# A change to a kernel

A Trainium2 kernel in raw Bass. Each change is traced through the code before it is run; then its result is given, and at the end why.

## The inputs

From the reference program:

~~~python
D_MODEL = 1024
BATCH = 1
SEQ = 256
DEPTH = 2
GRID_W = 64
RMS_EPS = 1e-6
LB_FLOOR = 1e-12
MASK_VALUE = -1e30
A_DK = 128
A_DV = A_DK
A_WIDTH = D_MODEL // 2
A_HEADS = A_WIDTH // A_DK
HGRN_CHUNK = 32
B_DH = 64
B_WIDTH = D_MODEL - A_WIDTH
B_HEADS = B_WIDTH // B_DH
NA_KR = 8
NA_KC = 16
C_CONFIGS = ((128, 1), (512, 4), (2048, 16))
C_GROUPS = len(C_CONFIGS)
C_DH = 64
C_WIDTH = D_MODEL // 2
C_HPG = C_WIDTH // C_DH
ATTN_BLOCK = 128
POOL_WINDOWS = (2, 4, 8, 16)
POOL_CH = D_MODEL - C_WIDTH
POOL_GC = POOL_CH // len(POOL_WINDOWS)
D_FF = ((8 * D_MODEL // 3 + 255) // 256) * 256
FFN_CONV = 3
EVEN_IN = 5 * A_WIDTH + 3 * B_WIDTH
ODD_IN = 3 * C_GROUPS * C_WIDTH + POOL_CH
MIX_W = D_MODEL
N_EVEN = (DEPTH + 1) // 2
N_ODD = DEPTH // 2
kernel_name = 'hybrid_hgrn2_natten_dilated_pool_encoder'
F32 = jnp.float32
_drawn_inputs = setup_inputs
def setup_inputs(seed: int = 0) -> dict:
    key = jax.random.key(seed)
    ks = jax.random.split(key, 20)
    nrm = lambda k, shape, s=1.0: s * jax.random.normal(k, shape, F32)
    return {
        'x': nrm(ks[0], (BATCH, SEQ, D_MODEL)),
        'c': nrm(ks[1], (BATCH, D_MODEL)),
        'ada_w': nrm(ks[2], (DEPTH, D_MODEL, 6 * D_MODEL), 0.5 * D_MODEL ** -0.5),
        'ada_b': nrm(ks[3], (DEPTH, 6 * D_MODEL), 0.02),
        'norm_mix_g': 1.0 + nrm(ks[4], (DEPTH, D_MODEL), 0.1),
        'norm_ffn_g': 1.0 + nrm(ks[5], (DEPTH, D_MODEL), 0.1),
        'even_w_in': nrm(ks[6], (N_EVEN, D_MODEL, EVEN_IN), D_MODEL ** -0.5),
        'even_w_out': nrm(ks[7], (N_EVEN, MIX_W, D_MODEL), MIX_W ** -0.5),
        'hgrn_lb_logits': nrm(ks[8], (N_EVEN, A_WIDTH)),
        'hgrn_norm_g': 1.0 + nrm(ks[9], (N_EVEN, A_DV), 0.1),
        'na_rpb': nrm(ks[10], (N_EVEN, B_HEADS, 2 * NA_KR - 1, 2 * NA_KC - 1), 0.1),
        'odd_w_in': nrm(ks[11], (N_ODD, D_MODEL, ODD_IN), D_MODEL ** -0.5),
        'odd_w_out': nrm(ks[12], (N_ODD, MIX_W, D_MODEL), MIX_W ** -0.5),
        'pool_w': nrm(ks[13], (N_ODD, len(POOL_WINDOWS), POOL_GC, POOL_GC), POOL_GC ** -0.5),
        'pool_scale': 1.0 + nrm(ks[14], (N_ODD, POOL_CH), 0.1),
        'ffn_w_up': nrm(ks[15], (DEPTH, D_MODEL, 2 * D_FF), D_MODEL ** -0.5),
        'ffn_conv_w': nrm(ks[16], (DEPTH, FFN_CONV, D_FF), FFN_CONV ** -0.5),
        'ffn_conv_b': nrm(ks[17], (DEPTH, D_FF), 0.02),
        'ffn_w_down': nrm(ks[18], (DEPTH, D_FF, D_MODEL), D_FF ** -0.5),
        'final_norm_g': 1.0 + nrm(ks[19], (D_MODEL,), 0.1),
    }
def setup_inputs(seed=0):
    import zlib
    import numpy as np
    out = dict(_drawn_inputs(seed))
    spreads = {}
    factors = {'hgrn_norm_g': 3.635, 'na_rpb': 8.0, 'pool_scale': 3.041, 'ffn_conv_b': 8.0}
    for name, (base, spread) in spreads.items():
        noise = np.random.default_rng([zlib.crc32(name.encode()), seed]).standard_normal(out[name].shape)
        drawn = base * np.exp(spread * noise) if base else spread * noise
        out[name] = __import__('jax').numpy.asarray(drawn.astype(out[name].dtype))
    for name, factor in factors.items():
        out[name] = (out[name] * factor).astype(out[name].dtype)
    return out
~~~

## The kernel

This version passes the check below. Parts that the changes do not touch are left out, as marked.

~~~python
from contextlib import ExitStack
from functools import partial
import numpy as np
import concourse.bass as bass
from concourse import mybir
ALU = mybir.AluOpType
ACT = mybir.ActivationFunctionType
AX_X = mybir.AxisListType.X
F32 = mybir.dt.float32
F32R = mybir.dt.float32r
I32 = mybir.dt.int32
P = 128
D = 1024
T = 256
KT = D // P
TT = T // P
# ... lines 17 to 20 left out
FT = D_FF // P
GRID_W, NA_KR, NA_KC = 64, 8, 16
NA_HEADS, DH = 8, 64
A_HEADS = 4
# ... lines 25 to 27 left out
SCALE = DH ** -0.5
# ... lines 29 to 32 left out
N_EI, N_EO, N_UP, N_DN, N_OI, N_OO = 16, 4, FT, FT // 2, 20, 4
# ... lines 34 to 41 left out
LEVELS = (1, 2, 4, 8, 16, 32, 64, 128)
GLA_STEPS = 1 + len(LEVELS)
GLA_DONE = 2 * GLA_STEPS - 1
SB = 64
SMALL = 1 + LEVELS.index(SB)
STEPS = 16
PAIRS = STEPS // 2
# ... lines 49 to 53 left out
C_NAT = C_HMEAN + P
# ... lines 55 to 58 left out
C_ALL = C_INV + 4 * T
V_C, V_ADAB = 0, 8
# ... lines 61 to 68 left out
def shape_constants():
# ... lines 70 to 75 left out
    half, b = p // 64, p % 64
# ... lines 77 to 101 left out
def encoder(nc, x, c, ada_w, ada_b, norm_mix_g, norm_ffn_g, even_w_in, even_w_out, hgrn_lb_logits, hgrn_norm_g,
            na_rpb, odd_w_in, odd_w_out, pool_w, pool_scale, ffn_w_up, ffn_conv_w, ffn_conv_b, ffn_w_down,
            final_norm_g, consts_in, out):
    with ExitStack() as ctx:
# ... lines 106 to 115 left out
        def sem(name):
            return ctx.enter_context(nc.semaphore(name))
# ... lines 118 to 125 left out
        consts = sb("consts", [P, C_ALL])
# ... lines 127 to 136 left out
        pstat = sb("pstat", [P, 4, 3, 2])
# ... lines 138 to 144 left out
        K = 1024
# ... lines 146 to 155 left out
        ze = at("ze", [P, N_EI, 512], F32, arena)
        nbias = at("nbias", [P, NA_HEADS, 6, GRID_W], F32, arena + 32 * K)
        ns = at("ns", [P, 4, T], F32, arena + 44 * K)
        npt = at("npt", [P, 2, 2, T], F32, arena + 48 * K)
        diag = at("diag", [P, A_HEADS * TT, SB], F32, arena + 20 * K)
        att = at("att", [P, A_HEADS, TT, T], F32, arena + 32 * K)
        qk = at("qk", [P, 4, A_HEADS * T], F32, arena + 52 * K)
        own_k = at("own_k", [P, A_HEADS * T], F32, h_at + 4 * K)[:]
        o_sq = at("o_sq", [P, A_HEADS * T], F32, arena + 44 * K)[:]
        o_rms = at("o_rms", [P, A_HEADS * T], F32, h_at + 8 * K)[:]
# ... lines 166 to 175 left out
        PADW = T + 16
        pu = at("pu", [P, 4, PADW], F32, arena + 52 * K)
        s2 = at("s2", [P, 4, PADW], F32, arena + 52 * K + 4352)
        s4 = at("s4", [P, 3, PADW], F32, arena + 52 * K + 2 * 4352)
        s8 = at("s8", [P, 2, PADW], F32, arena + 52 * K + 2 * 4352 + 3264)
        pmean = at("pmean", [P, 4, T], F32, arena + 52 * K)
        cs_low = at("cs_low", [P, 2, ROW], F32, arena + 66 * K)
        cs = [cs_low[:, 0, :], cs_low[:, 1, :], mod_acc[:, 3072:3072 + ROW], mod_acc[:, 3072 + ROW:3072 + 2 * ROW]]
        late_raw = at("late_raw", [P, 2, 1024], F32, arena + 52 * K)
        late_home = [ada_raw[:, 0, :], ada_raw[:, 1, :], late_raw[:, 0, :], late_raw[:, 1, :]]
        late_slot = [j % 4 if j < 12 else j % 2 for j in range(24)]
        fin = work[:, 0:KT // 2, :].rearrange("p k t -> p (k t)").rearrange("p (k f) -> p k f", f=P)
        y_tok = at("y_tok", [P, TT, D], F32, arena + 52 * K)
# ... lines 189 to 195 stand in the diff
        qT = ze[:, 0:2, :].rearrange("p u n -> p (u n)")
        fT = [ze[:, 2:4, :].rearrange("p u n -> p (u n)"), ze[:, 4:6, :].rearrange("p u n -> p (u n)")]
        tot = [ze[:, 2:6, :].rearrange("p u n -> p (u n)")]
        tot += [at(f"tot{n}", [P, 2 * A_HEADS * T >> n], F32, h_at + o)[:]
                for n, o in ((1, 0), (2, 12 * K), (3, 14 * K), (4, 15 * K), (5, 15 * K + 512), (6, 15 * K + 768))]
        gT = ze[:, 8:10, :].rearrange("p u n -> p (u n)")
        s_ident, s_const, s_x, s_rows = sem("s_ident"), sem("s_const"), sem("s_x"), sem("s_rows")
        bias_turned, bias_kept = sem("bias_turned"), sem("bias_kept")
        s_bias, s_odd, s_out = sem("s_bias"), sem("s_odd"), sem("s_out")
        first_landed = [sem(f"first_landed{k}") for k in range(KT)]
        w_landed = [sem(f"w_landed{i}") for i in range(RAW)]
        s_hi, s_lo, w_used = sem("s_hi"), sem("s_lo"), sem("w_used")
        ada_landed = [sem(f"ada_landed{i}") for i in range(2)]
        rest_landed = [sem(f"rest_landed{i}") for i in range(2)]
        late_landed = [sem(f"late_landed{i}") for i in range(4)]
        last_landed = [sem(f"last_landed{i}") for i in range(2)]
        ada_used, acc_zeroed, mod_summed, mod_ready = sem("ada_used"), sem("acc_zeroed"), sem("mod_summed"), sem("mod_ready")
        rows_turned, vecs_ready, x_turned, x_ready, cact_ready = (
            sem("rows_turned"), sem("vecs_ready"), sem("x_turned"), sem("x_ready"), sem("cact_ready"))
        gain_ready, norm_sq, norm_sum, rstd_ready, norm_mul, h_hi_ready, h_lo_ready = (
            sem("gain_ready"), sem("norm_sq"), sem("norm_sum"), sem("rstd_ready"), sem("norm_mul"), sem("h_hi_ready"),
            sem("h_lo_ready"))
        rms_ready, gla_rms, rstd_spread = sem("rms_ready"), sem("gla_rms"), sem("rstd_spread")
        sq_added, half_used, sq_summed, fin_ready = sem("sq_added"), sem("half_used"), sem("sq_summed"), sem("fin_ready")
        z_evicted, x_updated, dve_chain = sem("z_evicted"), sem("x_updated"), sem("dve_chain")
# ... lines 221 to 226 stand in the diff
        wrapped = sem("wrapped")
        lb_diff, lb_exp, lb_ready, gate_act, gates_ready, gla_done, diag_taken, att_copied, att_ready = (
            sem("lb_diff"), sem("lb_exp"), sem("lb_ready"), sem("gate_act"), sem("gates_ready"),
            sem("gla_done"), sem("diag_taken"),
            sem("att_copied"), sem("att_ready"))
        gla_out, gla_sq, gla_mean, gla_normed = sem("gla_out"), sem("gla_sq"), sem("gla_mean"), sem("gla_normed")
        own_ready, gla_grown = sem("own_ready"), sem("gla_grown")
        down_summed, mod_gathered, mod_kept = sem("down_summed"), sem("mod_gathered"), sem("mod_kept")
        pool_step, pool_mixed, pool_taken = sem("pool_step"), sem("pool_mixed"), sem("pool_taken")
        y_turned, y_copied = sem("y_turned"), [[sem(f"y_copied{t}{half}") for half in (0, 1)] for t in range(TT)]
        def stream(eng, first, count, unroll, step):
            trips = count // unroll
            if trips > 1:
# ... lines 240 to 247 left out
        def grow(eng, first, side, n, c):
            h, half = LEVELS[n], A_HEADS * T // 2
            to = qk[:, first:first + 2, c * half:(c + 1) * half].rearrange("p a (b two h) -> p a b two h", two=2,
                                                                            h=h)[:, :, :, side, :]
            total = tot[n].rearrange("p (d q) -> p d q", d=2)[:, :, c * half // h:(c + 1) * half // h]
            total = total.rearrange("p d (b two) -> p d b two", two=2)[:, :, :, 1 - side]
            return eng.tensor_tensor(to, to, total.unsqueeze(3).to_broadcast([P, 2, half // (2 * h), h]), ALU.mult)
        def side_of(a, h, side):
            return a.rearrange("p (b two h) -> p b two h", two=2, h=h)[:, :, side, :]
        block = ctx.enter_context(nc.Block())
        @block.sync
        def _(sp):
            sp.dma_start(consts[:, :C_HMEAN], consts_in[:, :C_HMEAN]).then_inc(s_ident, 16)
# ... lines 261 to 275 left out
            def load(i, n, src, halves_of="k"):
# ... lines 277 to 279 left out
                if halves_of == "k":
                    k = src.shape[1]
                    dst = w_raw[:, slot, :].rearrange("p (k n) -> p k n", k=k)
                    for part in (slice(0, k // 2), slice(k // 2, k)):
                        sp.dma_start(dst[:, part, :], src[:, part, :]).then_inc(w_landed[slot], 16)
                else:
                    dst = w_raw[:, slot, :].rearrange("p (k h n) -> p k h n", k=KT, h=2)
                    for h in (0, 1):
                        sp.dma_start(dst[:, :, h, :], src[:, :, h, :]).then_inc(w_landed[slot], 16)
# ... lines 289 to 303 left out
            sp.dma_start(consts[:, C_HMEAN:C_DIST], consts_in[:, C_HMEAN:C_DIST]).then_inc(s_const, 16)
            rpb_rows = 2 * NA_KC - 1
            for rr in (0, 1):
                first = (NA_KR - 1 - 2 - rr) * rpb_rows + NA_KC - 1 - (GRID_W - 1)
                src = bass.AP(na_rpb.tensor, na_rpb.offset + first,
                              [[1, GRID_W], [(2 * NA_KR - 1) * rpb_rows, NA_HEADS], [1, RPB_RUN]])
                sp.dma_start(nflip[rr * GRID_W:(rr + 1) * GRID_W, :, 0:RPB_RUN], src).then_inc(s_bias, 16)
# ... lines 311 to 344 left out
            for half in (0, 1):
                for t in range(TT):
                    cols = slice(half * 512, (half + 1) * 512)
# ... lines 348 to 351 left out
        def _(pool):
            def tile_in(l, k, q, slot, i2, t2):
                pool.wait_ge(ada_used, i2 * 2 + 2 * t2 + slot - 1)
                src = ada_w[l].rearrange("(k p) n -> k p n", p=P)[bass.ds(k, 1), :, q:q + 1024]
# ... lines 356 to 367 left out
            def link(ins):
                done[0] += 1
                ins.then_inc(pool_step, 1)
                pool.wait_ge(pool_step, done[0])
# ... lines 372 to 383 left out
            for h in range(A_HEADS):
                cols = slice(h * T, (h + 1) * T)
                ins = pool.tensor_scalar(qT[:, cols], qT[:, cols], lbt[:, 5, h:h + 1], None, ALU.mult)
            link(ins)
            for d in (0, 1):
                for h in range(A_HEADS):
                    cols = slice(h * T, (h + 1) * T)
# ... lines 391 to 393 left out
            for h in range(A_HEADS):
                cols = slice(h * T, (h + 1) * T)
# ... lines 396 to 442 left out
        def _(act):
            def split_hi(i, n, parts=(0, 1)):
# ... lines 445 to 449 left out
                for half in parts:
                    part = slice(half * UNIT // 2, (half + 1) * UNIT // 2)
                    nc.scalar.activation(w_hi[:, n % SPLIT, part], w_raw[:, n % RAW, part], ACT.Copy).then_inc(s_hi, 1)
# ... lines 453 to 459 left out
            def rms(idx):
                act.wait_ge(norm_sum, idx + 1)
                if idx:
                    to, frm = rcol[:, idx, :], aux[:, 0, 0:TT]
                else:
                    to, frm = rstd[:], aux[:, 0, 0:T]
                nc.scalar.activation(to, frm, ACT.Sqrt, bias=consts[:, C_EPS:C_EPS + 1]).then_inc(rms_ready, 1)
# ... lines 467 to 474 left out
            nc.scalar.activation(vecs[:, 0:V_ALL], aux[:, 0, 0:V_ALL], ACT.Copy).then_inc(vecs_ready, 1)
            act.wait_ge(vecs_ready, 1)
            nc.scalar.activation(cact[:], vecs[:, V_C:V_C + KT], ACT.Silu).then_inc(cact_ready, 1)
            for b in range(4):
                act.wait_ge(x_turned, b + 1)
                nc.scalar.activation(xT[:, 2 * b:2 * b + 2, :].rearrange("p k t -> p (k t)"), big[:, b, :],
                                     ACT.Copy).then_inc(x_ready, 1)
# ... lines 482 to 487 left out
            def in_step(first, zbuf, scale):
                def step(i, n):
                    act.wait_ge(w_used, i * 4 + n + 1)
                    to = zbuf[:, bass.ds(i * 4 + (n - first), 1), :].rearrange("p u n -> p (u n)")
                    nc.scalar.activation(to, acc[:, (n - first) % 2, :], ACT.Copy, scale=scale).then_inc(z_evicted, 1)
# ... lines 493 to 496 left out
            stream(act, EI, 12, 4, in_step(EI, ze, 1.0))
            act.wait_ge(lb_diff, 1)
            nc.scalar.activation(lbt[:, 1, :], lbt[:, 0, :], ACT.Exp).then_inc(lb_exp, 1)
            act.wait_ge(z_evicted, 10)
            for n in range(EI + 12, EI + N_EI):
                in_step(EI, ze, 1.0)(0, n)
                d = n - EI - 12
                if d == 0:
                    act.wait_ge(bias_kept, NA_HEADS)
                if d < 2:
                    nc.scalar.activation(qk[:, 3 * d, :], fT[d], ACT.Sigmoid, scale=-1.0).then_inc(gate_act, 1)
                    act.wait_ge(gate_act, 2 * d + 1)
                    nc.scalar.activation(fT[d], fT[d], ACT.Sigmoid).then_inc(gate_act, 1)
                elif d == 2:
                    nc.scalar.activation(qT, qT, ACT.Silu).then_inc(gate_act, 1)
            def attend_even(p):
# ... lines 513 to 519 stand in the diff
                    split_hi(0, EO, (p - 4,))
                if p in (6, 7):
                    split_hi(0, EO + 1, (p - 6,))
                r = p - 1
                if 0 <= r < PAIRS:
                    act.wait_ge(turned, 2 * r + 2)
                    if r >= 2:
                        act.wait_ge(attended, 2 * r - 2)
                    nc.scalar.activation(npt[:, r % 2].rearrange("p b k -> p (b k)"), aux[:, r % 2, :], ACT.Copy).then_inc(
                        probs_kept, 2)
                r = p - 2
                if r >= 0:
# ... lines 532 to 543 stand in the diff
            flat = att[:].rearrange("p h t n -> p h (t n)")
            for row, col in ((0, SB), (0, 7 * SB), (SB, 0), (SB, 6 * SB)):
                nc.scalar.activation(flat[row:row + SB, :, col:col + SB], big[row:row + SB, :, col:col + SB], ACT.Copy)
            act.wait_ge(gla_done, GLA_DONE)
            nc.scalar.activation(flat[:, 0:2, P:T + P], aux[:, 0, :].rearrange("p (h n) -> p h n", h=2), ACT.Copy).then_inc(att_copied, 1)
            for b in (0, 1):
                act.wait_ge(gla_out, b + 1)
                nc.scalar.activation(work[:, 2 * b:2 * b + 2, :].rearrange("p k t -> p (k t)"), big[:, b, :],
                                     ACT.Copy).then_inc(gla_sq, 1)
                nc.scalar.activation(o_sq[:, b * 512:(b + 1) * 512], big[:, b, :], ACT.Square).then_inc(gla_sq, 1)
            for b in (0, 1):
                act.wait_ge(gla_mean, b + 1)
                nc.scalar.activation(o_rms[:, b * 512:(b + 1) * 512], aux[:, b, :], ACT.Sqrt,
                                     bias=consts[:, C_EPS:C_EPS + 1]).then_inc(gla_rms, 1)
            for b in (0, 1):
                act.wait_ge(gla_normed, b + 1)
                nc.scalar.activation(h_hi[:, 2 * b:2 * b + 2, :], work[:, 2 * b:2 * b + 2, :], ACT.Copy).then_inc(h_hi_ready, 1)
# ... lines 561 to 572 left out
            def ffn(l, first_up, first_down, idx):
                norm(idx, mods[:, l, 24:32])
                def up_step(i, n):
# ... lines 576 to 590 left out
                    nc.scalar.activation(hid_hi[:, bass.ds(i * 4 + u, 1), :].rearrange("p u n -> p (u n)"),
                                         hid[:, a, :], ACT.Copy).then_inc(hid_hi_ready, 1)
# ... lines 593 to 602 left out
            def dilated(s):
                base, r = STEPS, s - 2
                if 0 <= r < STEPS:
                    act.wait_ge(turned, base + r + 1)
                    if r >= 2:
                        act.wait_ge(attended, base + r - 1)
                    nc.scalar.activation(cpt[:, r % 2, :], aux[:, r % 2, 0:ROW], ACT.Copy).then_inc(probs_kept, 1)
                if s < STEPS:
                    act.wait_ge(shifted, base + s + 1)
                    nc.scalar.activation(cs[s % 4], cs[s % 4], ACT.Exp, bias=stat[:, s % 4, 1:2],
                                         accum_out=stat[:, s % 4, 2:3]).then_inc(exp_done, 1)
                if s >= 5 and s % 2:
                    j = (s - 5) // 2
                    act.wait_ge(out_turned, j + 1)
                    nc.scalar.activation(by_residue(work[:, j // 2, :])[:, 2 * (j % 2):2 * (j % 2) + 2, :],
                                         big[:, 3, 0:P].rearrange("p (r b) -> p r b", r=2), ACT.Copy).then_inc(out_placed, 1)
            def odd_step(p):
                n, u, bank = OI + p, ODD[p], acc[:, p % 2, :]
                act.wait_ge(w_used, n + 1)
                if u < 14:
                    nc.scalar.activation(zo[:, u, :], bank, ACT.Copy, scale=SCALE if u < 6 else 1.0).then_inc(z_evicted, 1)
                elif u < 18:
                    for side in (0, 1):
                        lane = slice(64 * side, 64 * side + 64)
# ... lines 627 to 653 left out
            for s in range(BESIDE_ENDS, STEPS + 4):
# ... lines 655 to 659 left out
                if s in (12, STEPS + 3):
                    half = 0 if s == 12 else 1
# ... lines 662 to 675 left out
        def _(dve):
            chained = [0]
            def link(ins):
                chained[0] += 1
                ins.then_inc(dve_chain, 1)
                dve.wait_ge(dve_chain, chained[0])
# ... lines 682 to 700 left out
            def take_mods(e, l, first, count, bank):
                dve.wait_ge(mod_summed, e + 1)
                at = 48 * l + first
                cols = slice(V_ADAB + at, V_ADAB + at + count)
# ... lines 705 to 710 left out
            def reciprocal_rms(idx):
                dve.wait_ge(rms_ready, idx + 1)
                if idx:
                    dve.reciprocal(rcol[:, idx, :], rcol[:, idx, :]).then_inc(rstd_ready, 1)
                    dve.wait_ge(rstd_spread, idx)
                else:
                    dve.reciprocal(rstd[:], rstd[:]).then_inc(rstd_ready, 1)
                    dve.wait_ge(rstd_ready, idx + 1)
            LAG = 2
            def norm(idx, shift, order=lambda a: (a, a)):
# ... lines 721 to 724 left out
                for step in range(KT + LAG):
                    if step < KT:
                        dve.scalar_tensor_tensor(out=order(work[:, step, :])[0], in0=order(xT[:, step, :])[1],
                                                 scalar=gain[:, idx, step:step + 1], in1=order(by_token)[1], op0=ALU.mult,
                                                 op1=ALU.mult).then_inc(norm_mul, 1)
# ... lines 730 to 742 left out
            for k in range(KT):
                dve.wait_ge(first_landed[k], 16)
                if k == 0:
                    dve.tensor_scalar(sums, ada_first[k], cact[:, 0:1], None, ALU.mult).then_inc(ada_used, 1)
                else:
                    dve.wait_ge(ada_used, k)
                    dve.scalar_tensor_tensor(out=sums, in0=ada_first[k], scalar=cact[:, k:k + 1], in1=sums,
                                             op0=ALU.mult, op1=ALU.add).then_inc(ada_used, 1)
# ... lines 751 to 772 left out
            def keep_bias(first, last):
                for b in range(first, last):
                    dve.wait_ge(bias_turned, b + 1)
                    mask = consts[:, C_NAT:C_NAT + GRID_W].unsqueeze(1).to_broadcast([P, 6, GRID_W])
                    dve.tensor_tensor(nbias[:, b], big[:, b % 4, 0:6 * GRID_W].rearrange("p (e c) -> p e c", c=GRID_W), mask,
                                      ALU.add).then_inc(bias_kept, 1)
# ... lines 779 to 782 left out
            keep_bias(0, 4)
            in_step(EI + 10, (12, 13))
            in_step(EI + 11, (14, 15))
            keep_bias(4, NA_HEADS)
            for n, tiles in ((12, (16, 17)), (13, (18,)), (14, (19,)), (15, ())):
                in_step(EI + n, tiles)
            dve.wait_ge(lb_exp, 1)
            link(dve.reciprocal(lbt[:, 2, :], lbt[:, 1, :]))
            link(dve.tensor_tensor(lbt[:, 3, :], lbt[:, 1, :], lbt[:, 2, :], ALU.mult))
            link(dve.tensor_tensor(lbt[:, 0, :], lbt[:, 3, :], lbt[:, 3, :], ALU.subtract))
            dve.tensor_scalar(lbt[:, 4, :], lbt[:, 0, :], LB_FLOOR, None, ALU.max)
            dve.tensor_scalar(lbt[:, 5, :], lbt[:, 0, :], -1.0, 1.0, ALU.mult, ALU.add).then_inc(lb_ready, 1)
            def mark(ins):
# ... lines 796 to 850 stand in the diff
                for t in range(TT):
                    dve.tensor_copy(att[rows, :, t, t * P + SB * q:t * P + SB * (q + 1)],
                                    diag[rows].rearrange("p (h t) q -> p h t q", t=TT)[:, :, t, :])
            dve.wait_ge(gla_done, GLA_DONE)
            dve.tensor_copy(att[:, 2:4].rearrange("p h t n -> p h (t n)")[:, :, P:T + P],
                            aux[:, 1, :].rearrange("p (h n) -> p h n", h=2)).then_inc(att_ready, 1)
            mixed_lo(MIX_AT[0] + 1, slice(4, 8))
            keep_mods(1, 24, acc[:, 1])
            take_mods(1, 0, 16, 24, acc[:, 1])
            make_gain(1, 0, 32, V_NFFN)
            def head_pair(b):
                part = slice(b * 512, (b + 1) * 512)
                o = work[:, 2 * b:2 * b + 2, :].rearrange("p k t -> p (k t)")
                dve.wait_ge(gla_rms, b + 1)
                link(dve.reciprocal(o_rms[:, part], o_rms[:, part]))
                if b:
                    mixed_lo(MIX_AT[0] + 2, slice(0, 2))
                link(dve.scalar_tensor_tensor(out=o, in0=o, scalar=vecs[:, V_HG:V_HG + 1], in1=o_rms[:, part],
                                              op0=ALU.mult, op1=ALU.mult))
                dve.wait_ge(gate_act, 6)
                dve.tensor_tensor(o, o, gT[:, part], ALU.mult).then_inc(gla_normed, 1)
            head_pair(0)
            head_pair(1)
            mixed_lo(MIX_AT[0] + 3, slice(2, 4))
            def out_projection(l, first):
                sq = squared[1 + 2 * l]
                for n in range(first, first + N_EO):
                    last = n == first + N_EO - 1
                    if n >= first + 2:
# ... lines 880 to 883 left out
                        dve.tensor_tensor(sq[:, 0:2, :], sq[:, 0:2, :], sq[:, k:k + 2, :], ALU.add).then_inc(sq_added, 1)
                    for g in (0, 1):
# ... lines 886 to 890 left out
                        dve.scalar_tensor_tensor(out=xT[:, k, :], in0=acc[:, bank, g * T:(g + 1) * T],
                                                 scalar=mods[:, l, 16 + k:17 + k], in1=xT[:, k, :], op0=ALU.mult,
                                                 op1=ALU.add).then_inc(x_updated, 1)
# ... lines 894 to 910 left out
            def ffn(l, first_up, first_down, idx):
# ... lines 912 to 915 left out
                def up_step(adding):
                    def step(i, n):
# ... lines 918 to 922 left out
                        dve.scalar_tensor_tensor(out=conv[:, a, 1:T], in0=acc[:, a, 0:T - 1], scalar=tap(0),
                                                 in1=conv[:, a, 1:T], op0=ALU.mult, op1=ALU.add).then_inc(conv_taps, 1)
                        dve.wait_ge(conv_taps, nu * 2 + 1)
                        dve.scalar_tensor_tensor(out=conv[:, a, 0:T - 1], in0=acc[:, a, 1:T], scalar=tap(2),
                                                 in1=conv[:, a, 0:T - 1], op0=ALU.mult, op1=ALU.add).then_inc(conv_taps, 1)
                        split_lo(i, n + SPLIT, (0,))
                        dve.wait_ge(silu_ready, nu + 1)
                        dve.tensor_tensor(hid[:, a, :], gated[:, a, :], acc[:, a, T:2 * T], ALU.mult).then_inc(hid_ready, 1)
# ... lines 931 to 1026 left out
        def _(pe):
# ... lines 1028 to 1035 left out
            def feature_major(n, a, h_from=None, order=range(KT), per=1, beside=()):
                steps = [(k, g) for k in order for g in (0, 1)] if h_from is not None else \
                    [(k, g) for g in (0, 1) for k in range(KT)]
                for count, (k, g) in enumerate(steps):
                    if h_from is not None and count % (2 * per) == 0:
                        pe.wait_ge(h_lo_ready, h_from + count // (2 * per) + 1)
                    cols = slice(k * 256 + g * P, k * 256 + (g + 1) * P)
# ... lines 1043 to 1048 left out
            def token_major(n, a, order=None, beside=()):
                for t in range(TT):
                    for k in range(KT):
                        cols = slice(k * 256, (k + 1) * 256)
# ... lines 1053 to 1072 left out
            def norm_sum_of(idx, first=0, last=KT):
                for k in range(first, last):
                    pe.wait_ge(norm_sq, KT * idx + k + 1)
                    ins = pe.matmul(aux[:, 0, 0:T], mean_w, squared[idx][:, k, :], start=(k == 0), stop=(k == KT - 1),
                                    skip_group_check=True)
# ... lines 1078 to 1107 left out
            def last_of(n, a):
                for g in (0, 1):
                    if g:
                        pe.wait_ge(x_updated, (KT if n < OO else 3 * KT) - 2)
                    for k in range(KT):
                        cols = slice(k * 256 + g * P, k * 256 + (g + 1) * P)
# ... lines 1114 to 1128 left out
            def mod_turn(e, count, bank):
                pe.wait_ge(mod_kept, e + 1)
                pe.transpose(bank[:, P:P + count], mod_rows[0:count, :], ident[0:count, 0:count]).then_inc(mod_summed, 1)
# ... lines 1132 to 1135 left out
            for l in (0, 1):
                at0 = V_CW + l * 3 * FT
                ins = pe.transpose(aux[:, 0, at0:at0 + 3 * FT], rows_c[:, l, :], ident[0:3 * FT, 0:3 * FT])
            ins.then_inc(rows_turned, 1)
            pe.wait_ge(s_x, 16)
            for b in range(4):
                for k in (2 * b, 2 * b + 1):
                    for t in range(TT):
                        to = (k % 2) * T + t * P
                        ins = pe.transpose(big[:, b, to:to + P], x_tok[:, t, k * P:(k + 1) * P], ident)
                ins.then_inc(x_turned, 1)
            norm_sum_of(0)
            mod_sum(0, ADA1, 16, aux[:, 1])
            mod_turn(0, 16, aux[:, 1])
            units(EI, EI, 6, feature_major, z_evicted, 0, h_from=NORM_AT[0])
            units(EI, EI + 6, 2, token_major, z_evicted, 0)
            def turn_bias(first, last):
                for b in range(first, last):
                    if b >= 4:
                        pe.wait_ge(bias_kept, b - 3)
                    run = nflip[:, b, :]
                    windows = bass.AP(run.tensor, run.offset, [run.ap[0], [2 * NA_KC - 1, 6], [1, GRID_W]])
                    pe.matmul(big[:, b % 4, 0:6 * GRID_W], consts[:, C_FLIP:C_FLIP + P], windows, start=True,
                              stop=True).then_inc(bias_turned, 1)
            units(EI, EI + 8, 2, feature_major, z_evicted, 0)
            pe.wait_ge(s_const, 16)
            pe.wait_ge(s_bias, 16 * 2)
            turn_bias(0, 4)
            units(EI, EI + 10, 2, feature_major, z_evicted, 0)
# ... lines 1165 to 1250 stand in the diff
                    mod_part(24, acc[:, 1], range(24), 0, 6)
                elif s == SMALL:
                    mod_part(24, acc[:, 1], range(24), 6, 18)
                elif s == GLA_STEPS - 1:
                    mod_part(24, acc[:, 1], range(24), 18, 24)
            pe.wait_ge(att_copied, 1)
            pe.wait_ge(att_ready, 1)
            for b in (0, 1):
                for hd in (2 * b, 2 * b + 1):
                    for t in range(TT):
                        v = ze[:, 6 + hd // 2, t * T + (hd % 2) * P:t * T + (hd % 2 + 1) * P]
                        ins = pe.matmul(big[:, b, (hd % 2) * T:(hd % 2 + 1) * T], v, att[:, hd, t, :], start=(t == 0),
                                        stop=(t == TT - 1))
                ins.then_inc(gla_out, 1)
            def head_mean(b):
                pe.wait_ge(gla_sq, 2 * b + 2)
                pe.matmul(aux[:, b, :], hmean_w, o_sq[:, b * 512:(b + 1) * 512], start=True, stop=True).then_inc(
                    gla_mean, 1)
            def part_of(n, u, ks, ready, first=False, last=False):
                split_ready(0, 2, n)
                pe.wait_ge(h_lo_ready, ready)
                for count, k in enumerate(ks):
                    for g in (0, 1):
                        cols = slice(k * 256 + g * P, k * 256 + (g + 1) * P)
                        ins = three(acc[:, u, g * T:(g + 1) * T], (w_hi[:, n % SPLIT, cols], w_lo[:, n % SPLIT, cols]),
# ... lines 1276 to 1290 left out
            def ffn(l, first_up, first_down, idx):
                norm_sum_of_sums(idx, l)
                units(first_up, first_up, N_UP, feature_major, hid_ready, l * FT, h_from=NORM_AT[idx])
                def down_unit(i, n):
# ... lines 1295 to 1300 left out
                    for kk, g in order:
                        hk = bass.ds(i * 4 + (2 * u + kk), 1)
                        hh = [a[:, hk, :].rearrange("p u n -> p (u n)") for a in (hid_hi, hid_lo)]
                        cols = slice(kk * D + g * P, kk * D + (g + 1) * P)
# ... lines 1305 to 1407 left out
            def half_of(u, ks, ready, first):
                n = OO + u
                split_ready(0, 2, n)
                for count, k in enumerate(ks):
                    if k % 2 == 0:
                        pe.wait_ge(h_lo_ready, ready[k // 2])
                    for g in (0, 1):
                        cols = slice(k * 256 + g * P, k * 256 + (g + 1) * P)
# ... lines 1416 to 1481 left out
~~~

## The check

Each version is built for the chip and then run in the instruction-level simulator with its race detector on. The run must end, and the outputs must be finite and agree with the reference within bounds. A version can fail by a data race, a semaphore race, a deadlock, NaN or inf, wrong values, a read of memory that it has not written, or a refusal by the build. The simulator fills memory that was never written with NaN and refuses most reads of bytes that still belong to an earlier tile.

## Change 1, to the kernel above

~~~diff
--- before.py
+++ after.py
@@ -189,7 +189,7 @@
         acc = ctx.enter_context(nc.psum_tensor("acc", [P, 2, 512], F32))
         big = ctx.enter_context(nc.psum_tensor("big", [P, 4, 512], F32))
         aux = ctx.enter_context(nc.psum_tensor("aux", [P, 2, 512], F32))
-        diag_banks = [aux[:, 0], aux[:, 1], acc[:, 0], acc[:, 1]]
+        diag_banks = [aux[:, 0], None, big[:, 0], big[:, 1], big[:, 2], big[:, 3], aux[:, 1]]
         ident = consts[:, C_ID:C_ID + P]
         mean_w = consts[:, C_MEAN:C_MEAN + P]
         hmean_w = consts[:, C_HMEAN:C_HMEAN + P]
@@ -221,6 +221,7 @@
         conv_mid, conv_taps, silu_ready, hid_ready, hid_hi_ready, hid_lo_ready = (
             sem("conv_mid"), sem("conv_taps"), sem("silu_ready"), sem("hid_ready"), sem("hid_hi_ready"),
             sem("hid_lo_ready"))
+        scores_read = sem("scores_read")
         scored, shifted, exp_done, turned, probs_kept, attended, out_taken, out_turned, out_placed = (
             sem("scored"), sem("shifted"), sem("exp_done"), sem("turned"), sem("probs_kept"), sem("attended"),
             sem("out_taken"), sem("out_turned"), sem("out_placed"))
@@ -513,7 +514,7 @@
                 if p < PAIRS:
                     act.wait_ge(shifted, 2 * p + 2)
                     for b in (0, 1):
-                        nc.scalar.activation(big[:, 2 * (p % 2) + b, T:2 * T], ns[:, 2 * (p % 2) + b, :], ACT.Exp,
+                        nc.scalar.activation(big[:, 2 + p % 2, b * T:(b + 1) * T], big[:, 2 + p % 2, b * T:(b + 1) * T], ACT.Exp,
                                              bias=pstat[:, p % 4, 0, b:b + 1], accum_out=pstat[:, p % 4, 1, b:b + 1]).then_inc(
                             exp_done, 1)
                 if p in (4, 5):
@@ -532,12 +533,13 @@
                     act.wait_ge(attended, 2 * r + 2)
                     nc.scalar.activation(work[:, 4 + r // 2, (r % 2) * P:(r % 2 + 1) * P], acc[:, r % 2, 0:P],
                                          ACT.Copy).then_inc(out_placed, 1)
-            for p in range(PAIRS + 2):
+            for p in range(PAIRS + 1):
                 attend_even(p)
+            act.wait_ge(gla_done, 3)
+            nc.scalar.activation(diag[:], diag_banks[0].rearrange("p (b q) -> p b q", q=SB), ACT.Copy).then_inc(diag_taken, 1)
+            attend_even(PAIRS + 1)
             nc.scalar.activation(gT, gT, ACT.Silu).then_inc(gate_act, 1)
             preload(ACT.Sqrt)
-            act.wait_ge(gla_done, 1)
-            nc.scalar.activation(diag[:], diag_banks[0].rearrange("p (b q) -> p b q", q=SB), ACT.Copy).then_inc(diag_taken, 1)
             act.wait_ge(out_placed, STEPS // 2)
             nc.scalar.activation(h_hi[:, 4:8, :], work[:, 4:8, :], ACT.Copy).then_inc(h_hi_ready, 1)
             act.wait_ge(gla_done, GLA_DONE - 2)
@@ -796,55 +798,70 @@
                 chained[0] += 1
                 ins.then_inc(dve_chain, 1)
             def attend_even(p):
+                if p < PAIRS:
+                    a, h, e = p % 2, 2 * (p // 2), 2 - 2 * (p % 2)
+                    dve.wait_ge(scored, 2 * p + 2)
+                    if p >= 2:
+                        dve.wait_ge(out_taken, 2 * p - 2)
+                    for b in (0, 1):
+                        half = slice(b * T, (b + 1) * T)
+                        dve.scalar_tensor_tensor(out=big[:, 2 + a, half], in0=big[:, b, 0:T], scalar=SCALE, op0=ALU.mult,
+                                                 op1=ALU.add, in1=nbias[:, h + b, e:e + 4, :].rearrange("p e c -> p (e c)")
+                                                 ).then_inc(scores_read, 1)
+                    dve.wait_ge(scores_read, 2 * p + 2)
+                    dve.tensor_reduce(pstat[:, p % 4, 0, :], big[:, 2 + a, :].rearrange("p (b n) -> p b n", b=2), AX_X,
+                                      ALU.max, negate=True).then_inc(shifted, 2)
                 r = p - 1
                 if r >= 0:
                     dve.wait_ge(exp_done, 2 * r + 2)
                     link(dve.reciprocal(pstat[:, r % 4, 2, :], pstat[:, r % 4, 1, :]))
+                    if r >= 2:
+                        dve.wait_ge(turned, 2 * r - 2)
                     for b in (0, 1):
-                        a = 2 * (r % 2) + b
-                        dve.tensor_scalar(ns[:, a, :], big[:, a, T:2 * T], pstat[:, r % 4, 2, b:b + 1], None,
+                        dve.tensor_scalar(ns[:, 2 * (r % 2) + b, :], big[:, 2 + r % 2, b * T:(b + 1) * T], pstat[:, r % 4, 2, b:b + 1], None,
                                           ALU.mult).then_inc(out_taken, 1)
-                if p < PAIRS:
-                    a, h, e = p % 2, 2 * (p // 2), 2 - 2 * (p % 2)
-                    dve.wait_ge(scored, 2 * p + 2)
-                    if p >= 2:
-                        dve.wait_ge(turned, 2 * p - 2)
-                    for b in (0, 1):
-                        ins = dve.scalar_tensor_tensor(out=ns[:, 2 * a + b, :], in0=big[:, 2 * a + b, 0:T], scalar=SCALE,
-                                                       op0=ALU.mult, op1=ALU.add,
-                                                       in1=nbias[:, h + b, e:e + 4, :].rearrange("p e c -> p (e c)"))
-                        if b == 0:
-                            mark(ins)
-                    link(ins)
-                    dve.tensor_reduce(pstat[:, p % 4, 0, :], ns[:, 2 * a:2 * a + 2, :], AX_X, ALU.max, negate=True).then_inc(
-                        shifted, 2)
+            def next_total(n):
+                pairs = tot[n].rearrange("p (b two) -> p b two", two=2)
+                link(dve.tensor_tensor(tot[n + 1], pairs[:, :, 0], pairs[:, :, 1], ALU.mult))
             def dil_shift(s):
                 h, t = 2 * (s // 4) + s % 2, s // 2 % 2
                 col = C_DIST + t * ROW
                 return dve.scalar_tensor_tensor(out=cs[s % 4], in0=consts[:, col:col + ROW], scalar=-slope(0, h),
                                                 in1=big[:, s % 2, 0:ROW], op0=ALU.mult, op1=ALU.add)
-            for p in range(PAIRS + 1):
+            for p in range(PAIRS):
                 attend_even(p)
                 if p < 4:
                     add_first(ADA1_POOL + p)
+            dve.wait_ge(own_ready, 1)
+            next_total(0)
+            attend_even(PAIRS)
             def take_diag(s):
                 dve.wait_ge(gla_done, 2 * s + 1)
-                src = diag_banks[s % 4].rearrange("p (b q) -> p b q", q=SB)
                 dve.wait_ge(diag_taken, s)
                 col = C_LVL + (s - 1) * SB
-                mask = consts[:, col:col + SB].bitcast(I32).unsqueeze(1).to_broadcast([P, A_HEADS * TT, SB])
-                dve.copy_predicated(diag[:], mask, src).then_inc(diag_taken, 1)
-            dve.wait_ge(own_ready, 1)
+                mask = consts[:, col:col + SB].bitcast(I32).unsqueeze(1)
+                blocks = A_HEADS * TT
+                if s == 1:
+                    dve.wait_ge(out_placed, PAIRS)
+                    for c in (0, 1):
+                        ins = dve.copy_predicated(diag[:, c * blocks // 2:(c + 1) * blocks // 2, :],
+                                                  mask.to_broadcast([P, blocks // 2, SB]),
+                                                  acc[:, c, P:P + T].rearrange("p (b q) -> p b q", q=SB))
+                else:
+                    ins = dve.copy_predicated(diag[:], mask.to_broadcast([P, blocks, SB]),
+                                              diag_banks[s].rearrange("p (b q) -> p b q", q=SB))
+                ins.then_inc(diag_taken, 1)
             for n in range(len(LEVELS) - 1):
-                if n < len(LEVELS) - 2:
-                    pairs = tot[n].rearrange("p (b two) -> p b two", two=2)
-                    link(dve.tensor_tensor(tot[n + 1], pairs[:, :, 0], pairs[:, :, 1], ALU.mult))
+                if 0 < n < len(LEVELS) - 2:
+                    next_total(n)
                 for c in (0, 1):
-                    dve.wait_ge(gla_done, 2 * (n + 1) + c)
+                    dve.wait_ge(gla_done, 2 * (n + 1) + c if n else 1 + c)
                     grow(dve, 2, 1, n, c)
                     grow(dve, 0, 0, n, c).then_inc(gla_grown, 1)
-                if n:
-                    take_diag(n)
+                if n == 1:
+                    take_diag(1)
+                if 1 <= n and n + 1 < SMALL:
+                    take_diag(n + 1)
             dve.wait_ge(diag_taken, SMALL)
             for q in range(P // SB):
                 rows = slice(SB * q, SB * (q + 1))
@@ -1165,86 +1182,98 @@
             turn_bias(4, NA_HEADS)
             units(EI, EI + 12, 2, feature_major, z_evicted, 0)
             units(EI, EI + 14, 2, token_major, z_evicted, 0)
-            def attend_even(p):
-                if p < PAIRS:
-                    a, h, t = p % 2, 2 * (p // 2), p % 2
-                    if p >= 2:
-                        pe.wait_ge(shifted, 2 * p - 2)
-                    cols = (h // 2 % 2) * T
+            def score_even(p):
+                h, t = 2 * (p // 2), p % 2
+                if p:
+                    pe.wait_ge(scores_read, 2 * p)
+                cols = (h // 2 % 2) * T
+                for b in (0, 1):
+                    lane = slice(b * DH, (b + 1) * DH)
+                    ins = pe.matmul(big[:, b, 0:T], ze[lane, 10 + h // 4, cols + t * P:cols + (t + 1) * P],
+                                    ze[lane, 12 + h // 4, cols:cols + T], start=True, stop=True)
+                ins.then_inc(scored, 2)
+            def turn_even(r):
+                pe.wait_ge(out_taken, 2 * r + 2)
+                if r >= 2:
+                    pe.wait_ge(probs_kept, 2 * r - 2)
+                for b in (0, 1):
+                    for kt in range(TT):
+                        ins = pe.transpose(aux[:, r % 2, b * T + kt * P:b * T + (kt + 1) * P],
+                                           ns[:, 2 * (r % 2) + b, kt * P:(kt + 1) * P], ident)
+                ins.then_inc(turned, 2)
+            def out_even(r):
+                if r == 0:
+                    pe.wait_ge(z_evicted, N_EI)
+                if r >= 2:
+                    pe.wait_ge(out_placed, r - 1)
+                if r in (PAIRS - 4, PAIRS - 3):
+                    pe.wait_ge(own_ready, 1)
+                    pe.wait_ge(gates_ready, 1)
+                    within(1, r - PAIRS + 4).then_inc(gla_done, 1)
+                pe.wait_ge(probs_kept, 2 * r + 2)
+                h = 2 * (r // 2)
+                for kt in range(TT):
                     for b in (0, 1):
-                        lane = slice(b * DH, (b + 1) * DH)
-                        ins = pe.matmul(big[:, 2 * a + b, 0:T], ze[lane, 10 + h // 4, cols + t * P:cols + (t + 1) * P],
-                                        ze[lane, 12 + h // 4, cols:cols + T], start=True, stop=True)
-                    ins.then_inc(scored, 2)
-                r = p - 1
-                if 0 <= r < PAIRS:
-                    pe.wait_ge(out_taken, 2 * r + 2)
-                    if r >= 2:
-                        pe.wait_ge(probs_kept, 2 * r - 2)
-                    for b in (0, 1):
-                        for kt in range(TT):
-                            ins = pe.transpose(aux[:, r % 2, b * T + kt * P:b * T + (kt + 1) * P],
-                                               ns[:, 2 * (r % 2) + b, kt * P:(kt + 1) * P], ident)
-                    ins.then_inc(turned, 2)
-                r = p - 2
-                if 0 <= r < PAIRS:
-                    if r == 0:
-                        pe.wait_ge(z_evicted, N_EI)
-                    pe.wait_ge(probs_kept, 2 * r + 2)
-                    if r >= 2:
-                        pe.wait_ge(out_placed, r - 1)
-                    h = 2 * (r // 2)
-                    for kt in range(TT):
-                        for b in (0, 1):
-                            v = ze[:, 14 + h // 4, kt * T + (h % 4 + b) * DH:kt * T + (h % 4 + b + 1) * DH]
-                            ins = pe.matmul(acc[b * DH:(b + 1) * DH, r % 2, 0:P], v, npt[:, r % 2, b, kt * P:(kt + 1) * P],
-                                            start=kt == 0, stop=kt == TT - 1, skip_group_check=True)
-                    ins.then_inc(attended, 2)
-            pe.wait_ge(z_evicted, 14)
-            for p in range(PAIRS + 2):
-                attend_even(p)
+                        v = ze[:, 14 + h // 4, kt * T + (h % 4 + b) * DH:kt * T + (h % 4 + b + 1) * DH]
+                        ins = pe.matmul(acc[b * DH:(b + 1) * DH, r % 2, 0:P], v, npt[:, r % 2, b, kt * P:(kt + 1) * P],
+                                        start=kt == 0, stop=kt == TT - 1, skip_group_check=True)
+                ins.then_inc(attended, 2)
             S = A_HEADS * T
             flat = qk[:].rearrange("p a n -> p (a n)")
-            pe.wait_ge(own_ready, 1)
-            pe.wait_ge(gates_ready, 1)
-            for s in range(GLA_STEPS):
+            def within(s, c):
                 h = LEVELS[s - 1]
+                for hd in (2 * c, 2 * c + 1):
+                    for b in range(T // SB):
+                        tok = hd * T + b * SB
+                        row, col = (b % 2) * SB, (hd * TT + b // 2) * SB
+                        if s == 1:
+                            to = acc[row:row + SB, c, P + col - c * T:P + col - c * T + SB]
+                        else:
+                            to = diag_banks[s][row:row + SB, col:col + SB]
+                        if s == 0:
+                            ins = pe.matmul(to, own_k[:, tok:tok + SB], qT[:, tok:tok + SB], start=True, stop=True,
+                                            skip_group_check=True)
+                            continue
+                        for side, k, q in ((1, 0, 2), (0, 3, 1)):
+                            ins = pe.matmul(side_of(to, h, side), qk[:, k, tok:tok + SB],
+                                            side_of(qk[:, q, tok:tok + SB], h, side), start=True, stop=True,
+                                            skip_group_check=True)
+                return ins
+            def across(s, c):
+                h = LEVELS[s - 1]
+                for hd in (2 * c, 2 * c + 1):
+                    for b in range(T // (2 * h)):
+                        for d in (0, 1):
+                            left, right = 2 * h * b, 2 * h * b + h
+                            ktok, qtok = (left, right) if d == 0 else (right, left)
+                            row, t = ktok % P, ktok // P
+                            k0, q0 = (0 if d == 0 else 3) * S + hd * T + ktok, (2 if d == 0 else 1) * S + hd * T + qtok
+                            to = aux[:, c, (hd % 2) * T + d * P:(hd % 2) * T + (d + 1) * P] if h == P else \
+                                big[row:row + h, hd, t * T + qtok:t * T + qtok + h]
+                            ins = pe.matmul(to, flat[:, k0:k0 + h], flat[:, q0:q0 + h], start=True, stop=True,
+                                            skip_group_check=True)
+                return ins
+            pe.wait_ge(z_evicted, 14)
+            score_even(0)
+            for p in range(PAIRS + 1):
+                if p + 1 < PAIRS:
+                    score_even(p + 1)
+                if p >= 1:
+                    turn_even(p - 1)
+                if p == PAIRS:
+                    pe.wait_ge(probs_kept, 2 * PAIRS - 2)
+                    within(0, 0)
+                    within(0, 1).then_inc(gla_done, 1)
+                if p >= 2:
+                    out_even(p - 2)
+            out_even(PAIRS - 1)
+            for s in range(2, GLA_STEPS):
+                if s >= SMALL - 1:
+                    pe.wait_ge(probs_kept, 2 * PAIRS)
+                    pe.wait_ge(diag_taken, min(s - 1, SMALL))
                 for c in (0, 1):
-                    if s >= 2:
-                        pe.wait_ge(gla_grown, 2 * (s - 2) + c + 1)
-                    if s >= 4 and s < SMALL and c == 0:
-                        pe.wait_ge(diag_taken, s - 3)
-                    if s == 2 and c == 0:
-                        pe.wait_ge(out_placed, PAIRS)
-                    if s == SMALL + 1 and c == 0:
-                        pe.wait_ge(diag_taken, SMALL - 1)
-                    for hd in (2 * c, 2 * c + 1):
-                        if s < SMALL:
-                            for b in range(T // SB):
-                                tok = hd * T + b * SB
-                                row, col = (b % 2) * SB, (hd * TT + b // 2) * SB
-                                to = diag_banks[s % 4][row:row + SB, col:col + SB]
-                                if s == 0:
-                                    ins = pe.matmul(to, own_k[:, tok:tok + SB], qT[:, tok:tok + SB], start=True, stop=True,
-                                                    skip_group_check=True)
-                                    continue
-                                for side, k, q in ((1, 0, 2), (0, 3, 1)):
-                                    ins = pe.matmul(side_of(to, h, side), qk[:, k, tok:tok + SB],
-                                                    side_of(qk[:, q, tok:tok + SB], h, side), start=True, stop=True,
-                                                    skip_group_check=True)
-                            continue
-                        for b in range(T // (2 * h)):
-                            for d in (0, 1):
-                                left, right = 2 * h * b, 2 * h * b + h
-                                ktok, qtok = (left, right) if d == 0 else (right, left)
-                                row, t = ktok % P, ktok // P
-                                k0, q0 = (0 if d == 0 else 3) * S + hd * T + ktok, (2 if d == 0 else 1) * S + hd * T + qtok
-                                to = aux[:, c, (hd % 2) * T + d * P:(hd % 2) * T + (d + 1) * P] if h == P else \
-                                    big[row:row + h, hd, t * T + qtok:t * T + qtok + h]
-                                ins = pe.matmul(to, flat[:, k0:k0 + h], flat[:, q0:q0 + h], start=True, stop=True,
-                                                skip_group_check=True)
-                    if s or c:
-                        ins.then_inc(gla_done, 1)
+                    pe.wait_ge(gla_grown, 2 * (s - 2) + c + 1)
+                    (within if s < SMALL else across)(s, c).then_inc(gla_done, 1)
                 if s == SMALL - 1:
                     pe.wait_ge(ada_used, ADA2)
                     pe.wait_ge(diag_taken, 4)
~~~

### Trace

**Step 1. Hunks in order.**
- `diag_banks` grows to seven entries: s=0 in `aux[:,0]`, s=1 None, s=2..5 in `big[:,0..3]`, s=6 in `aux[:,1]`.
- A semaphore `scores_read` is added.
- ACT: `Exp` now runs in place on `big[:, 2 + p%2, b*T:(b+1)*T]`. The diag copy moves before `attend_even(PAIRS + 1)` and waits `gla_done` 3.
- DVE: shifted scores go to `big[:,2+a]`, and normalised probabilities to `ns`. `next_total(0)` and the `own_ready` wait move before `attend_even(8)`. `take_diag(1)` reads `acc[:,c,P:P+T]`. The `gla_done` waits of n=0 become 1+c.
- PE: the loop is split into `score_even`, `turn_even`, `out_even`, `within` and `across`. `within(1,c)` runs inside `out_even(4)` and `out_even(5)`, and `within(0,*)` at p=8.

**Step 2. Do the score banks collide?** PE writes `big[:,0:2, 0:T]`. `score_even(p)` waits `scores_read` 2p, and DVE adds 2 per pair: score 1 waits 2, score 7 waits 14. Both reads of the previous pair are complete by then. For p=0, `keep_bias(4,8)` read the same banks. PE waits `z_evicted` 14; ACT's 14th eviction is issued after `act.wait_ge(bias_kept, NA_HEADS)` at d==0. That wait covers it.

**Step 3. Banks 2 and 3.** DVE writes `big[:,2+a]`, waits `scores_read` 2p+2 before its reduction, then raises `shifted`. ACT's Exp waits `shifted` 2p+2, and DVE reads the result after `exp_done` 2r+2. DVE rewrites the bank at p+2 after `out_taken` 2(p+2)-2 = 2p+2, which is pair p's own reads. While ACT works in bank 2+p%2, DVE touches only the other one. The operands are legal: one PSUM tensor input (`big[:,b]`), `nbias` in SBUF, fp32 output. The Trainium skill allows VectorE at most one PSUM tensor input and wants 4-byte writes, so both hold.

`pstat` has four slots. Slot p is rewritten at p+4, after DVE waited `exp_done` for p; ACT's accumulator at p+4 follows a `shifted` raised behind the linked reciprocal.

**Step 4. `ns`, `aux`, `npt`.** DVE writes `ns` for r after `turned` 2r-2, so pair r-2 is transposed. PE turns r after `out_taken` 2r+2 and `probs_kept` 2r-2. ACT copies into `npt[r%2]` after `turned` 2r+2 and `attended` 2r-2. Each is a clean two-deep ring.

**Step 5. Is the loop free of a cycle?** At trip p PE needs `out_taken` 2p from DVE trip p, whose Exp comes from ACT trip p-1, whose scores PE issued at trip p-2 or earlier. `out_even(p-2)` needs `probs_kept` 2p-2, from ACT trip p-1, and `out_placed` p-3, from ACT trip p-2. ACT trip p needs `turned` 2p and `attended` 2p-2, both from PE trip p.

At the end, p=8: `turn_even(7)` waits `out_taken` 16; `within(0,*)` waits `probs_kept` 14 (ACT trip 7); `out_even(6)` gives `attended` 14, which lets ACT finish trip 8. ACT then waits `gla_done` 3, already issued, copies, and trip 9 waits `attended` 16 from `out_even(7)`, which needs `probs_kept` 16 and `out_placed` 6. No cycle among printed lines. `own_ready` and `gates_ready` are raised in Pool lines left out; the printed Pool lines follow gate and `lbt` work that is done before the attention loop.

**Step 6. `acc` shared by outputs and level 1.** `out_even(4)` waits `out_placed` 3, so bank 0's last reader (r=2) is done before `within(1,0)` writes columns 128..383 of bank 0. `out_even(5)` waits 4, so r=3 is done with bank 1. ACT may then be reading only the opposite bank.

Can the later `start=kt == 0` spoil the level-1 data? A first matmul clears the bits over bank and quadrants, not the data, as the Trainium skill's PSUM page states, and nothing adds there afterwards. Nor does `within` fall between kt=0 and kt=1 of an output group: it precedes both.

DVE reads `acc` after `gla_done` 3 and `out_placed` 8, so no PE output write or ACT read remains. The columns agree: `P + col - c*T` gives 128..383, and c covers blocks 4c..4c+3 of `diag`.

**Step 7. `gla_done` arithmetic.** `within(1,0)` gives 1, `within(1,1)` gives 2, `within(0,1)` gives 3, then two for each of s=2..8: 17 = `GLA_DONE`. Step s ends at 2s+1 for s≥1: s=2 at 5, s=6 at 13, s=7 at 15 = `GLA_DONE - 2`. `take_diag(s)` waits 2s+1, which matches.

The n=0 grow of half c waits 1+c, exactly the level-1 reader of that half. `within(0)` reads `own_k` and `qT`, which grow does not write. n=1 waits 4 and 5, s=2's two halves.

**Step 8. Reuse of the diag banks.**
- s=0 writes `aux[:,0]` after `probs_kept` 14, ACT's r=6 read; turn 7 uses `aux[:,1]`.
- s=2,3 write `big` 0 and 1 after `gla_grown` 1, behind DVE's last score reads.
- s=4,5 write `big` 2 and 3; PE itself waited `out_taken` 16.
- s=6 writes `aux[:,1]` after `probs_kept` 16.
- - s=7 writes in all four banks of `big` after `diag_taken` 6 (takes 0..5), and s=8 overwrites `aux` after 7.

`mod_part` into `acc[:,1]` follows `diag_taken` 5, past `take_diag(1)`.

Progress: s=6 wants take 4 (n=3), s=7 wants take 5 (n=4) and `gla_grown` 11 (n=5), and s=8 wants take 6 (n=5) and `gla_grown` 13 (n=6). All are issued before DVE waits on those steps.

**Step 9. SBUF overlays moved in time.** `diag` lies at arena+20K, 2 KiB, which is `ze` unit 10, a query unit. ACT writes it after `gla_done` 3, and score 7 was issued at p=6, earlier on the PE whose matmuls complete in order. Values sit in units 14 and 15, untouched. `next_total(0)` writes `tot[1]`, 4 KiB at `h_at`, below `own_k`; it still follows `own_ready`, and the input projections precede the `scored` values DVE has waited for. `h_hi[:, 4:8]` is written after `gla_done` 3, so the `own_k` reads are finished wherever those bytes overlap.

**Step 10. Names and totals.** `within` is defined before the first `out_even` call. `diag_banks[1]` is None, but s=1 takes the `acc` branch. `scored`, `shifted`, `exp_done`, `turned`, `attended`, `probs_kept` and `out_taken` still total 16, so the dilated stage's `base` counts hold. `diag_taken` totals 7 = `SMALL`.

**Step 11. Weighing.** No printed line leaves an access unordered or a wait unmet. The riskiest new access is level 1 in `acc` beside the attention outputs, closed by `pe.wait_ge(out_placed, r - 1)` and DVE's `out_placed` wait. The residual risk is the unseen Pool lines behind `own_ready`. The forecast is that the version passes.

Verdict before the run: it passes the check (chance of passing: 86 in 100).

### Result

The version passed the check. It also gave the right result on a Trainium2 chip.

## Why change 1 passed

A near version failed with a data race:

~~~text
PsumBankConflict: PSUM bank conflict (core 0): PE WRITE(big) and the earlier PE WRITE(big) both use PSUM bank 2, partitions 0-31, and nothing orders them: the earlier instruction is PE instruction #822 and engine PE is only synchronized with PE instructions through #725. PSUM collision: two Tensor Engine matmuls from different row tiles (stationary operands at SBUF partitions 0 and 64, tiling mode 64x128) write the same PSUM bank quadrant (partitions 0-127 and 0-127) without ordering. The PE array runs different row tiles of one tiling mode concurrently; on trn2 this is NRT error 1004 (PSUM_COLLISION) at 4 or more fp32 columns per matmul and silently wrong sums at 1-2 columns.
[cut]
~~~

From that version to this one:

~~~diff
--- before.py
+++ after.py
@@ -222,4 +222,5 @@
             sem("conv_mid"), sem("conv_taps"), sem("silu_ready"), sem("hid_ready"), sem("hid_hi_ready"),
             sem("hid_lo_ready"))
+        scores_read = sem("scores_read")
         scored, shifted, exp_done, turned, probs_kept, attended, out_taken, out_turned, out_placed = (
             sem("scored"), sem("shifted"), sem("exp_done"), sem("turned"), sem("probs_kept"), sem("attended"),
@@ -801,12 +802,12 @@
                     a, h, e = p % 2, 2 * (p // 2), 2 - 2 * (p % 2)
                     dve.wait_ge(scored, 2 * p + 2)
+                    if p >= 2:
+                        dve.wait_ge(out_taken, 2 * p - 2)
                     for b in (0, 1):
                         half = slice(b * T, (b + 1) * T)
-                        ins = dve.scalar_tensor_tensor(out=big[:, 2 + a, half], in0=big[:, a, half], scalar=SCALE,
-                                                       op0=ALU.mult, op1=ALU.add,
-                                                       in1=nbias[:, h + b, e:e + 4, :].rearrange("p e c -> p (e c)"))
-                        if b == 0:
-                            mark(ins)
-                    link(ins)
+                        dve.scalar_tensor_tensor(out=big[:, 2 + a, half], in0=big[:, b, 0:T], scalar=SCALE, op0=ALU.mult,
+                                                 op1=ALU.add, in1=nbias[:, h + b, e:e + 4, :].rearrange("p e c -> p (e c)")
+                                                 ).then_inc(scores_read, 1)
+                    dve.wait_ge(scores_read, 2 * p + 2)
                     dve.tensor_reduce(pstat[:, p % 4, 0, :], big[:, 2 + a, :].rearrange("p (b n) -> p b n", b=2), AX_X,
                                       ALU.max, negate=True).then_inc(shifted, 2)
@@ -1183,11 +1184,11 @@
             units(EI, EI + 14, 2, token_major, z_evicted, 0)
             def score_even(p):
-                a, h, t = p % 2, 2 * (p // 2), p % 2
-                if p >= 2:
-                    pe.wait_ge(shifted, 2 * p - 2)
+                h, t = 2 * (p // 2), p % 2
+                if p:
+                    pe.wait_ge(scores_read, 2 * p)
                 cols = (h // 2 % 2) * T
                 for b in (0, 1):
                     lane = slice(b * DH, (b + 1) * DH)
-                    ins = pe.matmul(big[:, a, b * T:(b + 1) * T], ze[lane, 10 + h // 4, cols + t * P:cols + (t + 1) * P],
+                    ins = pe.matmul(big[:, b, 0:T], ze[lane, 10 + h // 4, cols + t * P:cols + (t + 1) * P],
                                     ze[lane, 12 + h // 4, cols:cols + T], start=True, stop=True)
                 ins.then_inc(scored, 2)
~~~

The place most likely to break is the score pair in `score_even`. Its two matmuls take `ze[lane, ...]` with `lane = slice(b * DH, (b + 1) * DH)`, so b=0 starts at partition 0 and b=1 at 64: different row tiles, with no wait between them. The message and the PSUM skill page give the rule: row tiles of one tiling mode run concurrently and may not write one bank quadrant unordered. PE issue order does not protect them.

The near version wrote `big[:, a, b * T:(b + 1) * T]`, putting both row tiles in one bank; disjoint columns did not help. The message names stationary operands at 0 and 64 and PSUM bank 2, likely `big[:, 0]` if `acc` holds banks 0 and 1. This version writes `big[:, b, 0:T]`, one bank per row tile. The kernel before the change was protected the same way, by `big[:, 2 * a + b, 0:T]`.

Each bank is now reused by every pair, so `pe.wait_ge(scores_read, 2 * p)` holds the next scores until DVE's 2p reads are done. DVE's own result goes to `big[:, 2 + a, half]`, refilled only after `out_taken` 2p - 2. The PSUM page says hardware raises 1004 for such a collision; no chip run of the near version is shown.

The trace in hindsight. The outcome was right, but the decisive row-tile risk was never asked. Step 2 checks reuse of `big[:,0:2, 0:T]` between pairs and closes it with `scores_read`, correctly; it does not compare the pair's two matmuls, at partitions 0 and 64, with each other. One sentence of Step 7 is false, without harm: "Step s ends at 2s+1 for s≥1" does not hold for s=1, which by the step's own count ends at 2, the third increment being that of `within(0,1)`; `take_diag(1)` waits for 3, which is still enough. The recounts hold: `scores_read` waits of 2 to 14, `gla_done` 17, `diag_taken` 7, `acc` columns 128..383. Steps 5 and 11 rested on left-out Pool lines for `own_ready` and `gates_ready`; the pass settles that those waits are met in the simulator, and the chip run gave the right result.

To carry over. When a change moves PSUM outputs of matmuls of one tiling mode whose stationary operands start at different partitions, such as 0 and 64, check that those row tiles write separate bank quadrants or have a wait or an explicit drain between them; disjoint columns and PE issue order are not enough.
